# A change to a kernel

A Trainium2 kernel in Tile. Each change is traced through the code before it is run; then its result is given, and at the end why.

## The inputs

From the reference program:

~~~python
D_MODEL = 1024
BATCH = 1
SEQ = 1024
DEPTH = 1
CHUNK = 64
Q_BLOCK = 128
SB_HEAD_DIM = 64
SB_HEADS = D_MODEL // 128
SB_WIDTH = SB_HEADS * SB_HEAD_DIM
SSM_WIDTH = D_MODEL // 2
SSM_GROUP = 16
SSM_GROUPS = SSM_WIDTH // SSM_GROUP
SSM_STATE = 64
N_MEM = 256
XA_HEADS = 4
XA_HEAD_DIM = D_MODEL // XA_HEADS
D_FF = 11 * D_MODEL // 4
CONV_WIDTH = 3
RMS_EPS = 1e-6
IN_WIDTH = 3 * SB_WIDTH + SSM_WIDTH + 2 * D_MODEL
kernel_name = "hybrid_stickbreak_s5_memxattn_convffn"
_drawn_inputs = setup_inputs
def setup_inputs(seed: int = 0) -> dict:
    key = jax.random.key(seed)
    ks = jax.random.split(key, 32)
    L, D, G, P, C = DEPTH, D_MODEL, SSM_GROUPS, SSM_STATE, SSM_GROUP
    gain = lambda k: 1.0 + _normal(k, (L, D), 0.05)
    return {
        "x": _normal(ks[0], (BATCH, SEQ, D), 1.0),
        "mem": _normal(ks[1], (BATCH, N_MEM, D), 1.0),
        "norm_mix_pre": gain(ks[2]),
        "norm_mix_post": gain(ks[3]),
        "w_in": _normal(ks[4], (L, D, IN_WIDTH), D ** -0.5),
        "b_gate": _normal(ks[5], (L, 2 * D), 0.01),
        "ssm_a_re": -0.5 + _normal(ks[6], (L, G, P), 0.01),
        "ssm_a_im": jnp.pi * jnp.arange(P, dtype=jnp.float32)[None, None, :] + _normal(ks[7], (L, G, P), 0.01),
        "ssm_log_dt": jax.random.uniform(ks[8], (L, G), jnp.float32, math.log(1e-3), math.log(1e-1)),
        "ssm_b_re": _normal(ks[9], (L, G, P, C), (2 * C) ** -0.5),
        "ssm_b_im": _normal(ks[10], (L, G, P, C), (2 * C) ** -0.5),
        "ssm_c_re": _normal(ks[11], (L, G, C, P), (2 * P) ** -0.5),
        "ssm_c_im": _normal(ks[12], (L, G, C, P), (2 * P) ** -0.5),
        "ssm_d": _normal(ks[13], (L, SSM_WIDTH), 1.0),
        "ssm_w_glu": _normal(ks[14], (L, SSM_WIDTH, SSM_WIDTH), SSM_WIDTH ** -0.5),
        "ssm_b_glu": _normal(ks[15], (L, SSM_WIDTH), 0.01),
        "w_branch_attn": _normal(ks[16], (L, SB_WIDTH, D), SB_WIDTH ** -0.5),
        "w_branch_ssm": _normal(ks[17], (L, SSM_WIDTH, D), SSM_WIDTH ** -0.5),
        "w_out": _normal(ks[18], (L, D, D), D ** -0.5),
        "norm_xa_pre": gain(ks[19]),
        "norm_xa_post": gain(ks[20]),
        "norm_mem": gain(ks[21]),
        "xa_wq": _normal(ks[22], (L, D, D), D ** -0.5),
        "xa_wk": _normal(ks[23], (L, D, D), D ** -0.5),
        "xa_wv": _normal(ks[24], (L, D, D), D ** -0.5),
        "xa_wo": _normal(ks[25], (L, D, D), D ** -0.5),
        "norm_ffn_pre": gain(ks[26]),
        "norm_ffn_post": gain(ks[27]),
        "ffn_w_up": _normal(ks[28], (L, D, 2 * D_FF), D ** -0.5),
        "ffn_conv_w": _normal(ks[29], (L, CONV_WIDTH, 2 * D_FF), CONV_WIDTH ** -0.5),
        "ffn_conv_b": _normal(ks[30], (L, 2 * D_FF), 0.01),
        "ffn_w_down": _normal(ks[31], (L, D_FF, D), D_FF ** -0.5),
    }
def setup_inputs(seed=0):
    import zlib
    import numpy as np
    out = dict(_drawn_inputs(seed))
    spreads = {}
    factors = {'b_gate': 8.0,
     'ssm_a_re': 64.0,
     'ssm_b_re': 3.708,
     'ssm_b_im': 3.676,
     'ssm_c_re': 3.647,
     'ssm_c_im': 3.682,
     'ssm_b_glu': 33.472,
     'ffn_conv_b': 7.978}
    for name, (base, spread) in spreads.items():
        noise = np.random.default_rng([zlib.crc32(name.encode()), seed]).standard_normal(out[name].shape)
        drawn = base * np.exp(spread * noise) if base else spread * noise
        out[name] = __import__('jax').numpy.asarray(drawn.astype(out[name].dtype))
    for name, factor in factors.items():
        out[name] = (out[name] * factor).astype(out[name].dtype)
    return out
~~~

## The kernel

This version passes the check below. Parts that the changes do not touch are left out, as marked.

~~~python
import math
from contextlib import ExitStack, contextmanager
import concourse.bass as bass
import concourse.tile as tile
from concourse import mybir
from concourse.masks import make_identity
from concourse._compat import with_exitstack
F32 = mybir.dt.float32
F32R = mybir.dt.float32r
BF16 = mybir.dt.bfloat16
AF = mybir.ActivationFunctionType
ALU = mybir.AluOpType
# ... lines 13 to 15 left out
P = 128
S = 1024
D = 1024
KT = D // P
# ... lines 20 to 36 left out
def kernel_body(ctx: ExitStack, tc: tile.TileContext, a: dict, out: bass.AP, dbg=None):
    nc = tc.nc
    V, G, C, T = nc.vector, nc.gpsimd, nc.scalar, nc.tensor
    dma = nc.sync.dma_start
    const = ctx.enter_context(tc.tile_pool(name="const", bufs=1, side="left"))
    wpool = ctx.enter_context(tc.tile_pool(name="wpool", bufs=6, side="left"))
    dpool = ctx.enter_context(tc.tile_pool(name="dpool", bufs=1, space=DRAM))
    ha = ctx.enter_context(tc.tile_pool(name="ha", bufs=4, side="left"))
# ... lines 45 to 50 left out
    x1_d = dpool.tile([KT, P, D], F32, name="x1_d")
    x2_d = dpool.tile([KT, P, D], F32, name="x2_d")
# ... lines 53 to 72 left out
    def banks(**tags):
        outer = dict(psum)
        with tc.tile_pool(name="ps_" + "_".join(tags), bufs=1, space=PSUM, reuse_waits="tile") as pool:
# ... lines 76 to 80 left out
    def ps(tag):
        pool, w, n = psum[tag]
        return pool.tile([P, w], F32, tag=tag, name="ps_" + tag, bufs=n)
# ... lines 84 to 96 left out
    def f(ap):
        return ap.bitcast(F32)
    def wload(src, n=1024, lo=None):
        ws = wpool.tile([P, 1024], F32, tag="ws", name="ws", bufs=WS)
        wl = wpool.tile([P, 1024], F32R, tag="w", name="wl")
        wh = wpool.tile([P, 1024], F32R, tag="w", name="wh")
        dma(ws[:, :n], src)
        C.copy(wh[:, :n], ws[:, :n])
        if lo == "dma":
            C.mul(wl[:, :n], ws[:, :n], -1.0)
            G.dma_start(wl[:, :n], src, accum_op=ALU.add)
            return wh, wl
        (lo or V).tensor_tensor(wl[:, :n], ws[:, :n], f(wh[:, :n]), op=ALU.subtract)
        return wh, wl
    def mm3(acc, sh, sl, mh, ml, first, last):
        T.matmul(acc, sh, mh, start=first, stop=False)
        T.matmul(acc, sh, ml, start=False, stop=False)
        T.matmul(acc, sl, mh, start=False, stop=last)
    def split(dh, dl, src, lo=None):
        C.copy(dh, src)
        (lo or V).tensor_tensor(dl, src, f(dh), op=ALU.subtract)
    def projT_steps(acc, w, nk, hsl):
        wh, wl = w
# ... lines 120 to 123 left out
    def projT(acc, w, nk, hsl):
        drain(projT_steps(acc, w, nk, hsl))
    def projN_steps(acc, chunks, stat, lo=None, order=None, have=None):
        have = {} if have is None else have
        order = order or range(len(chunks))
        for c in order:
            if c not in have:
                have[c] = wload(chunks[c], lo=lo)
            wh, wl = have[c]
            for k2 in range(2):
                k = 2 * c + k2
                for i in range(len(acc)):
                    sh, sl = stat(i, k)
# ... lines 137 to 139 left out
    def projN(acc, chunks, stat, lo=None):
        for _ in projN_steps(acc, chunks, stat, lo):
# ... lines 142 to 146 left out
        def __call__(self, slots=1):
# ... lines 148 to 151 left out
    def pump(steps, n=1):
        for _ in range(n):
            next(steps, None)
    def drain(steps):
        for _ in steps:
            pass
    def rstd_of(pool, ss, two=False):
        r = pool.tile([P, 1], F32, tag="rstd", name="rstd", bufs=3)
        if two:
            V.tensor_tensor(r, ss[:, 0:1], ss[:, 1:2], op=ALU.add)
            V.tensor_scalar(r, r, 1.0 / D, EPS, op0=ALU.mult, op1=ALU.add)
        else:
            V.tensor_scalar(r, ss[:, 0:1], 1.0 / D, EPS, op0=ALU.mult, op1=ALU.add)
        o = pool.tile([P, 1], F32, tag="rstd2", name="rstd2", bufs=3)
        G.tensor_tensor(o, r, mhalf, op=ALU.pow)
        return o
    def norm_rows(pool, xt, xn, gain):
        ss = pool.tile([P, 2], F32, tag="ss", name="ss", bufs=3)
        C.activation(xn, xt, AF.Square, accum_out=ss[:, 0:1])
        r = rstd_of(pool, ss)
        V.scalar_tensor_tensor(xn, xt, r, gain, op0=ALU.mult, op1=ALU.mult)
    def rows_T(tag, xn, put):
        for kk in range(2):
            tp = ps(tag)
            for k in range(4):
                T.transpose(tp[:, k * P:(k + 1) * P], xn[:, (4 * kk + k) * P:(4 * kk + k + 1) * P], ident)
            put(kk, tp.rearrange("p (k t) -> p k t", k=4))
# ... lines 179 to 185 left out
    hT = [[ha.tile([P, 4, S], F32R, tag="ha", name=f"hT{j}{kk}") for kk in range(2)] for j in range(2)]
# ... lines 187 to 191 left out
    ra.enter_context(banks(m=(512, 4), f=(512, 4)))
    pa = ra.enter_context(tc.tile_pool(name="pa", bufs=1, side="right"))
    r0 = ExitStack()
    p0 = r0.enter_context(tc.tile_pool(name="p0", bufs=1, side="right", reuse_waits="tile"))
    gpre = p0.tile([P, D], F32, name="gpre")
    dma(gpre, a["g_mix_pre"].partition_broadcast(P))
    for t in range(KT):
        xt = p0.tile([P, D], F32, tag="xt", name="xt", bufs=4)
        dma(xt, a["x"][t * P:(t + 1) * P, :])
        xn = p0.tile([P, D], F32, tag="xn", name="xn", bufs=2)
# ... lines 202 to 204 left out
    def v_quad(qd, lo=None):
        acc = four("f")
# ... lines 207 to 213 left out
    drain(v_quad(0))
    def gate_early(gi, pool, tag, bufs, lo=G):
# ... lines 216 to 225 left out
        acc = projN(four("mf"[uh]), [a["w_in_N"][1, c] for c in range(4)],
                    lambda i, k: (h_hi(k, slice(4 * uh + i, S, 8)), h_lo(k, slice(4 * uh + i, S, 8))))
# ... lines 228 to 233 left out
    pq = rp.enter_context(tc.tile_pool(name="pq", bufs=1, side="right", reuse_waits="tile"))
# ... lines 235 to 248 left out
    dt, xr, xr8, mag = s32("dt"), s32("xr"), s32("xr8"), s32("mag")
    rho = pa.tile([P, 32], F32, name="rho")
    G.tensor_tensor(dt, ec, ldt, op=ALU.pow)
    V.tensor_tensor(xr, a_re, dt, op=ALU.mult)
    V.tensor_scalar(xr8, xr, 8.0, None, op0=ALU.mult)
    G.tensor_tensor(mag, ec, xr, op=ALU.pow)
    G.tensor_tensor(rho, ec, xr8, op=ALU.pow)
# ... lines 256 to 261 left out
    V.tensor_scalar(nq, nq, MAGIC, None, op0=ALU.add)
# ... lines 263 to 279 left out
    for n in (1, 2, 4):
        sh = [P, 32, n]
# ... lines 282 to 292 left out
    V.tensor_tensor(den, a_re, a_re, op=ALU.mult)
    V.tensor_tensor(t32, a_im, a_im, op=ALU.mult)
    V.tensor_tensor(den, den, t32, op=ALU.add)
    V.reciprocal(inv, den)
    V.tensor_tensor(cr, nr, a_re, op=ALU.mult)
    V.tensor_tensor(t32, ni, a_im, op=ALU.mult)
    V.tensor_tensor(cr, cr, t32, op=ALU.add)
    V.tensor_tensor(cr, cr, inv, op=ALU.mult)
    V.tensor_tensor(ci, ni, a_re, op=ALU.mult)
    V.tensor_tensor(t32, nr, a_im, op=ALU.mult)
    V.tensor_tensor(ci, ci, t32, op=ALU.subtract)
    V.tensor_tensor(ci, ci, inv, op=ALU.mult)
# ... lines 305 to 310 left out
    tx = pq.tile(gc, F32, tag="tmp", name="tx", bufs=2)
    tx2 = pq.tile(gc, F32, tag="tmp", name="tx2", bufs=2)
    crb, cib = bc(cr, 2, gc), bc(ci, 2, gc)
    V.tensor_scalar(tx2, b2, sg, None, op0=ALU.mult)
    V.tensor_tensor(X, b1, crb, op=ALU.mult)
    V.tensor_tensor(tx, tx2, cib, op=ALU.mult)
    V.tensor_tensor(X, X, tx, op=ALU.add)
    V.tensor_tensor(Xs, tx2, crb, op=ALU.mult)
    V.tensor_tensor(tx, b1, cib, op=ALU.mult)
    V.tensor_tensor(Xs, Xs, tx, op=ALU.subtract)
# ... lines 321 to 330 left out
    pb = rs.enter_context(tc.tile_pool(name="pb", bufs=1, side="right"))
    octets = {}
    def ssm_setup(o):
# ... lines 334 to 338 left out
        tb = pb.tile([P, 8, 64], F32, tag="tb", name="tb")
        tb2 = pb.tile([P, 8, 64], F32, tag="tb2", name="tb2")
        for k in range(7):
            n = 1 << k
            sh = [P, 8, n]
# ... lines 344 to 354 left out
        for q in range(2):
            gs = slice(g0 + 4 * q, g0 + 4 * q + 4)
            sh = [P, 4, 8, 16]
# ... lines 358 to 374 left out
    def ssm_front(o, q, fill):
# ... lines 376 to 378 left out
        sh = [P, 4, 8, 16]
# ... lines 380 to 394 left out
        V.tensor_tensor(F1, prb, y1b, op=ALU.mult)
        G.tensor_tensor(tq1, pib, y2b, op=ALU.mult)
        V.tensor_tensor(F1, F1, tq1, op=ALU.add)
        V.tensor_tensor(F2, prb, y2b, op=ALU.mult)
        G.tensor_tensor(tq2, pib, y1b, op=ALU.mult)
        G.tensor_tensor(F2, F2, tq2, op=ALU.subtract)
# ... lines 401 to 419 left out
        G.tensor_tensor(bp, bp, bt, op=ALU.add)
# ... lines 421 to 452 left out
        yield from v_quad(1, lo=V)
        for gi in EARLY_SSM:
            yield from gate_early(gi, pa, "vt", 1, lo=V)
    steps = ssm_fill()
# ... lines 457 to 465 left out
    drain(steps)
    rs.close()
    rg = ExitStack()
    pg = rg.enter_context(tc.tile_pool(name="pg", bufs=1, side="right", reuse_waits="tile"))
# ... lines 470 to 486 left out
    rb.enter_context(banks(z=(512, 3), w=(512, 2), o=(512, 1), f=(512, 2)))
    pat = rb.enter_context(tc.tile_pool(name="pat", bufs=2, side="right", reuse_waits="tile"))
    qk, vo, half = {}, {}, [None]
    def qk_proj(pp):
        Q = [pat.tile([P, S], F32R, tag=f"q{i}", name=f"q{i}") for i in range(2)]
        K = [pat.tile([P, S], F32R, tag=f"k{i}", name=f"k{i}") for i in range(2)]
        kl = [pat.tile([P, S], F32R, tag=f"kl{i}", name=f"kl{i}") for i in range(2)]
        qk[pp] = Q, K, kl
        for idx, hi, scale in ((4 + pp, K, 1.0), (pp, Q, 0.125)):
            w = wload(a["w_in_T"][idx])
            for h in range(2):
# ... lines 498 to 501 left out
                for i in range(2):
                    ln, xl = slice(64 * i, 64 * i + 64), slice(64 - 64 * i, 128 - 64 * i)
                    lo = kl[i][:, sl] if hi is K else ql
# ... lines 505 to 512 left out
    def att_values(pp):
# ... lines 514 to 516 left out
        for hd in range(2):
            vv = pat.tile([P, KT, P], F32R, tag="vv", name="vv")
            m_, x_ = slice(64 * hd, 64 * hd + 64), slice(64 - 64 * hd, 128 - 64 * hd)
            src = v32[:, :, 64 * hd:64 * hd + 64]
# ... lines 521 to 524 left out
    def att_weights(pp, hd, c, fill):
        Q, K, kl = qk[pp]
        ww = []
        for qi in (2 * c, 2 * c + 1):
            nk = (qi + 1) * P
            qs = slice(qi * P, (qi + 1) * P)
# ... lines 531 to 548 left out
    def att_apply(pp, hd, c, ww, fill):
        vv = vo[pp][hd]
        lanes = slice(64 * hd, 64 * hd + 64)
        xl = slice(64 - 64 * hd, 128 - 64 * hd)
        o_ps = ps("o")
        pend_w = []
        def weigh(kp, wth, wtl):
            for kt in (2 * kp, 2 * kp + 1):
                q0 = P if kt == 2 * c + 1 else 0
                for wt in (wth, wtl):
                    T.matmul(o_ps[:, q0:256], vv[:, kt], wt[:, (kt % 2) * 256 + q0:(kt % 2) * 256 + 256],
                             start=(kt == 0 and wt is wth), stop=(kt == 2 * c + 1 and wt is wtl),
                             skip_group_check=True)
        for kp in range(c + 1):
            w_ps = ps("w")
# ... lines 564 to 570 left out
            for sl in ((slice(0, 512),) if kp < c else (slice(0, 256), slice(384, 512))):
                split(wth[:, sl], wtl[:, sl], w_ps[:, sl])
            fill()
            if kp > 0:
                weigh(kp - 1, *pend_w.pop(0))
            pend_w.append((wth, wtl))
        fill()
        weigh(c, *pend_w.pop(0))
# ... lines 579 to 581 left out
        cs_ = slice((c % 2) * 256, (c % 2 + 1) * 256)
        C.copy(oT[lanes, cs_], o_ps[lanes, 0:256])
        V.tensor_copy(ox[xl, cs_], o_ps[xl, 0:256])
        if c % 2:
            dma(ox[lanes, :], ox[xl, :])
            G.tensor_tensor(oT[lanes, :], oT[lanes, :], ox[lanes, :], op=ALU.add)
            dma(oa_d[pp][lanes, (c // 2) * 512:(c // 2 + 1) * 512], oT[lanes, :])
    def att_fill(pp):
        if pp < 3:
            yield from qk_proj(pp + 1)
        for gi in EARLY_ATT[pp]:
            yield from gate_early(gi, pat, "glog", 2)
    steps = qk_proj(0)
    pend = []
    for pp in range(4):
        drain(steps)
        steps = att_fill(pp)
        fill = Fill(steps, 32 * (pp < 3) + 16 * len(EARLY_ATT[pp]), 52)
        att_values(pp)
        for n in range(8):
            pend.append((pp, n // 4, n % 4, att_weights(pp, n // 4, n % 4, fill)))
            if len(pend) == 2:
                att_apply(*pend.pop(0), fill)
    att_apply(*pend.pop(0), fill)
    drain(steps)
    rb.close()
    rm = ExitStack()
    rm.enter_context(banks(f=(512, 6), t=(512, 2)))
    pm = rm.enter_context(tc.tile_pool(name="pm", bufs=1, side="right", reuse_waits="tile"))
    mg = [pm.tile([P, S], F32, name=f"mg{i}") for i in range(KT)]
    rc_ = ExitStack()
    pc = rc_.enter_context(tc.tile_pool(name="pc", bufs=2, side="right", reuse_waits="tile"))
    gates, branch = {}, {}
    early = EARLY_SSM + sum(EARLY_ATT, ())
    def gate(br, d):
# ... lines 617 to 622 left out
        w = wload(a["w_in_T"][8 + gi])
        gates[br, d] = gt = pc.tile([P, S], F32, tag="gt", name="gt", bufs=3)
        for h in range(2):
            sl = slice(h * 512, (h + 1) * 512)
            acc = ps("f")
            projT(acc, w, KT, lambda k: (h_hi(k, sl), h_lo(k, sl)))
            C.activation(gt[:, sl], acc, AF.Sigmoid, bias=bgate[:, gi:gi + 1])
    def branch_in(br):
        oh, ol = [], []
        for i in range(4):
# ... lines 633 to 636 left out
            split(th, tl, o32)
# ... lines 638 to 640 left out
    def merge(br, d):
        oh, ol = branch[br]
        w = wload(a[("w_bs_T", "w_ba_T")[br]][d], 512)
        gt = gates[br, d]
        for h in range(2):
            sl = slice(h * 512, (h + 1) * 512)
            acc = ps("f")
# ... lines 648 to 650 left out
            else:
                V.tensor_tensor(gt[:, sl], acc, gt[:, sl], op=ALU.mult)
                G.tensor_tensor(mg[d][:, sl], mg[d][:, sl], gt[:, sl], op=ALU.add)
    memT = pc.tile([P, 2, KT, 256], F32R, name="memT", bufs=1)
    def mem_norm():
        gme = gain_row(pc, "g_mem")
        for t in range(2):
            xt = pc.tile([P, D], F32, tag="o32", name="xm")
            dma(xt, a["mem"][t * P:(t + 1) * P, :])
            xn = pc.tile([P, D], F32, tag="o32", name="xmn")
            norm_T(pc, "t", xt, xn, gme,
                   lambda kk: (memT[:, 0, 4 * kk:4 * kk + 4, t * P:(t + 1) * P],
                               memT[:, 1, 4 * kk:4 * kk + 4, t * P:(t + 1) * P]))
    def mem_k(m):
        w = wload(a["xa_wk_T"][m])
        acc = ps("t")[:, :256]
        projT(acc, w, KT, lambda k: (memT[:, 0, k, :], memT[:, 1, k, :]))
        kt32 = pc.tile([P, 512], F32, tag="kv", name="kt32")
        C.copy(kt32[:, :256], acc)
        dma(mk_d[:, m, :], kt32[:, :256])
    def mem_v(dh):
        acc = [ps("t"), ps("t")]
        for _ in projN_steps(acc, [a["xa_wv_N"][dh, c] for c in range(4)],
                             lambda i, k: (memT[:, 0, k, i * P:(i + 1) * P], memT[:, 1, k, i * P:(i + 1) * P])):
            yield
        for i in range(2):
            v32 = pc.tile([P, 512], F32, tag="kv", name="mv32")
            C.copy(v32, acc[i])
            dma(mv_d[:, i, dh * 512:(dh + 1) * 512], v32)
# ... lines 680 to 683 left out
    for br in range(2):
        for d in range(KT):
            if d + 2 < KT:
                gate(br, d + 2)
            elif br == 0:
                gate(1, d + 2 - KT)
# ... lines 690 to 692 left out
            else:
                if d % 4 == 0:
                    vs = mem_v(d // 4)
                pump(vs, 4 if d % 4 < 3 else 99)
# ... lines 697 to 699 left out
    hb = ctx.enter_context(tc.tile_pool(name="hb", bufs=4, side="left", reuse_waits="tile"))
    mT = []
    for h in range(2):
        mh = hb.tile([P, KT, 512], F32R, tag="hb", name=f"mh{h}")
        ml = hb.tile([P, KT, 512], F32R, tag="hb", name=f"ml{h}")
        for d in range(KT):
            split(mh[:, d], ml[:, d], mg[d][:, h * 512:(h + 1) * 512])
        mT.append((mh, ml))
    rm.close()
    rps = ExitStack()
    rps.enter_context(banks(m=(512, 6), t=(512, 2)))
    class OutProj:
        def __init__(self, pool, h, oT_, wname, xres, gpost, gpre, xout, put):
            self.__dict__.update(locals())
            self.xn = {}
            self.ys = [pool.tile([P, D], F32, tag="y", name="y", bufs=4) for _ in range(4)]
            self.ss = [pool.tile([P, 2], F32, tag="ss2", name="ss2", bufs=8) for _ in range(4)]
        def steps(self, dh, acc, tiles=range(4), lo=G, order=None, have=None):
            tiles = list(tiles)
            yield from projN_steps(acc, [a[self.wname][dh, c] for c in range(4)],
                                   lambda i, k: (self.oT_[0][:, k, tiles[i] * P:(tiles[i] + 1) * P],
                                                 self.oT_[1][:, k, tiles[i] * P:(tiles[i] + 1) * P]),
                                   lo=lo, order=order, have=have)
            for n, i in enumerate(tiles):
                ysl = self.ys[i][:, dh * 512:(dh + 1) * 512]
                C.activation(ysl, acc[n], AF.Square, accum_out=self.ss[i][:, dh:dh + 1])
                V.tensor_tensor(ysl, acc[n], self.gpost[:, dh * 512:(dh + 1) * 512], op=ALU.mult)
        def mm(self, dh, acc, tiles=range(4), lo=G):
            drain(self.steps(dh, acc, tiles, lo))
        tag, xr, turns, xbufs = "t", "xn", range(4), 2
        def rows(self, i):
            pool, y = self.pool, self.ys[i]
            t = 4 * self.h + i
            xr = pool.tile([P, D], F32, tag=self.xr, name="xr", bufs=self.xbufs)
            dma(xr, self.xres(t))
            r = rstd_of(pool, self.ss[i], two=True)
            V.scalar_tensor_tensor(y, y, r, xr, op0=ALU.mult, op1=ALU.add)
            dma(self.xout(t), y)
            self.xn[i] = xr if self.xr == "xn" else pool.tile([P, D], F32, tag="xn", name="xn", bufs=2)
            norm_rows(pool, y, self.xn[i], self.gpre)
        def turn(self, i):
            rows_T(self.tag, self.xn.pop(i), lambda kk, tp: self.put(i, kk, tp))
        def finish(self):
            for n in range(5):
                if n < 4:
                    self.rows(self.turns[n])
                    yield
                if n > 0:
                    self.turn(self.turns[n - 1])
                    yield
    r5 = ExitStack()
    p5 = r5.enter_context(tc.tile_pool(name="p5", bufs=1, side="right", reuse_waits="tile"))
    gmp = gain_row(p5, "g_mix_post")
    gxp = gain_row(p5, "g_xa_pre")
    h2 = [tuple(ha.tile([P, KT, 512], F32R, tag="ha", name=f"h2{n}{h}") for n in "hl") for h in range(2)]
    def mix_out(h):
        def put(i, kk, tp):
            split(*(d[:, 4 * kk:4 * kk + 4, i * P:(i + 1) * P] for d in h2[h]), tp)
        return OutProj(p5, h, mT[h], "w_out_N", lambda t: a["x"][t * P:(t + 1) * P, :], gmp, gxp,
                       lambda t: x1_d[t], put)
    m0 = mix_out(0)
    m0.mm(0, four("m"))
    m0.mm(1, four("m"))
    m1 = mix_out(1)
    m0.xr = m1.xr = "xr"
    mk = hb.tile([P, 2, KT, 256], F32R, tag="hb", name="mk")
    mv = hb.tile([P, 2, 2, D], F32R, tag="hb", name="mv")
    def mem_load():
        for dst, src in ((mk, mk_d), (mv, mv_d)):
            d3 = dst.rearrange("p s a b -> p s (a b)")
            s2_ = src.rearrange("p a b -> p (a b)")
            for i in range(2):
                sl = slice(i * 1024, (i + 1) * 1024)
                m32 = p5.tile([P, 1024], F32, tag="m32", name="m32", bufs=1)
                dma(m32, s2_[:, sl])
                split(d3[:, 0, sl], d3[:, 1, sl], m32)
                yield
    st, fin, ml = m1.steps(0, four("m")), m0.finish(), mem_load()
    pump(st, 10)
    for _ in range(7):
        pump(fin)
        pump(st, 3)
    drain(st)
    drain(fin)
    st = m1.steps(1, four("m"))
    for _ in range(4):
# ... lines 786 to 792 stand in the diff
            w = wload(a["xa_wq_T"][4 * hp + m], lo=G)
            acc = ps("m")
            yield from projT_steps(acc, w, KT, lambda k: (h2[h][0][:, k, :], h2[h][1][:, k, :]))
            split(qt[:, 0, m], qt[:, 1, m], acc)
    st, fin = xa_q(0, 0), m1.finish()
    pump(fin, 2)
    pump(st, 12)
    for _ in range(6):
        pump(fin)
        pump(st, 4)
    drain(fin)
    drain(st)
    r5.close()
    rps.close()
    rps.enter_context(banks(m=(512, 4), a=(512, 3), t=(512, 1)))
    r6 = ExitStack()
    p6 = r6.enter_context(tc.tile_pool(name="p6", bufs=1, side="right", reuse_waits="tile"))
    gap = gain_row(p6, "g_xa_post")
# ... lines 811 to 816 stand in the diff
        sc = ps("a").rearrange("p (t m) -> p t m", t=2)
        for t in range(2):
            ts_ = slice((2 * tp + t) * P, (2 * tp + t + 1) * P)
            for k in range(2):
                m = 2 * (hd % 2) + k
                mm3(sc[:, t], qt[:, 0, m, ts_], qt[:, 1, m, ts_], mk[:, 0, 2 * hd + k, :], mk[:, 1, 2 * hd + k, :],
                    k == 0, k == 1)
        fill(2)
        mx = p6a.tile([P, 2], F32, tag="mx", name="mx", bufs=2)
        V.reduce_max(mx, sc, axis=AX.X)
        V.tensor_scalar(mx, mx, -1.0 / 16, None, op0=ALU.mult)
        pt = p6a.tile(s3, F32, tag="pt", name="pt", bufs=3)
        sm = p6a.tile([P, 2], F32, tag="sm", name="sm", bufs=2)
        for t in range(2):
            C.activation(pt[:, t], sc[:, t], AF.Exp, bias=mx[:, t:t + 1], scale=1.0 / 16, accum_out=sm[:, t:t + 1])
        V.reciprocal(sm, sm)
# ... lines 833 to 840 stand in the diff
                T.transpose(tr[:, m * 256 + t * P:m * 256 + (t + 1) * P], pt[:, t, m * P:(m + 1) * P], ident)
        ph = p6a.tile(s3, F32R, tag="ph", name="ph", bufs=2)
        pl = p6a.tile(s3, F32R, tag="pl", name="pl", bufs=2)
        split(ph, pl, tr.rearrange("p (m t) -> p m t", m=2))
        fill(2)
        av = ps("a")
        for k in range(2):
# ... lines 848 to 869 stand in the diff
    p6b = r6.enter_context(tc.tile_pool(name="p6b", bufs=1, side="right", reuse_waits="tile"))
    quad = {"S4a": p6b.tile([P, 2, 4, 256], F32R, name="qS4a")}
    def operand(pool, tag, name):
        quad[name] = pool.tile([P, 2, 4, 512], F32R, tag=tag, name="q" + name)
# ... lines 874 to 931 stand in the diff
            self.wv = None
        def load_g(self):
            self.wg = wpool.tile([P, 1024], F32, tag="ws", name="wg", bufs=WS)
            dma(self.wg, a["ffn_up_T"][self.p])
        def load_v(self):
            self.wv = p7.tile([P, 1024], F32, tag="wv", name="wv")
            dma(self.wv, a["ffn_up_T"][NF + self.p])
        def add(self, name, x, y):
            self.t[name] = t = p7.tile([P, 512], F32, tag="tt", name="t" + name, bufs=4)
            V.tensor_tensor(t, x, y, op=ALU.subtract)
            return t
        def load_first(self):
            for n in ("wv", "wg"):
                w = wpool.tile([P, 1024], F32, tag="ws", name=n, bufs=WS)
                setattr(self, n, w)
                dma(w, a["ffn_up_T"][self.p + (NF if n == "wv" else 0)])
        def first(self, *prods):
            bm = {u: wpool.tile([P, 2, 512], F32R, tag="w", name="bm") for u in prods}
# ... lines 950 to 958 stand in the diff
                if u > 4:
                    split(bm[u][:, 0], bm[u][:, 1], self.t[u])
                ops[self.p, u] = bm[u]
        def operand(self, prod):
            bm = wpool.tile([P, 2, 512], F32R, tag="w", name="bm")
            lo_, hi_ = slice(0, 512), slice(512, 1024)
            if prod in (1, 2, 3):
                w, sl, n = {1: (self.wg, lo_, self.p), 2: (self.wg, hi_, self.p), 3: (self.wv, hi_, NF + self.p)}[prod]
                if self.p == 1 and prod < 3:
                    split(bm[:, 0], bm[:, 1], w[:, sl], lo=G)
                    return bm
                C.mul(bm[:, 1], w[:, sl], -1.0)
                G.dma_start(bm[:, 1], a["ffn_up_T"][n][:, sl], accum_op=ALU.add)
                C.copy(bm[:, 0], w[:, sl])
                return bm
            if prod == 5:
                src = self.add("1", self.wv[:, lo_], self.wg[:, lo_])
            elif prod == 6:
                src = self.add("2", self.wv[:, hi_], self.t["1"])
            elif prod == 7:
                src = self.add("3", self.wv[:, hi_], self.wv[:, lo_])
            else:
                if self.p == 0:
                    t2 = f(ops[0, 6])
                    src = self.add("4", self.add("4a", self.wg[:, hi_], t2[:, 0]), t2[:, 1])
                else:
                    src = self.add("4", self.wg[:, hi_], self.t["2"])
            split(bm[:, 0], bm[:, 1], src)
            return bm
    LEFT = {1: "A11", 2: "A12", 3: "S4", 4: "A22", 5: "S1", 6: "S2", 7: "S3"}
    order = []
    for p in range(1, NF):
        order += [(p, 2), (p - 1, 4), (p, 1), (p, 5), (p, 6), (p, 3), (p, 7)]
    order.append((NF - 1, 4))
    pairs = [Pair(p) for p in range(NF)]
    ops, accs, todo = {}, {}, iter(order)
    def prep():
        u = next(todo, None)
        if u is not None:
            ops[u] = pairs[u[0]].operand(u[1])
# ... lines 999 to 1005 stand in the diff
        if prod in (1, 2, 5) and cols.start == 0:
            accs[p, prod] = ps("p")
        whole = accs[p, {1: 1, 6: 1, 7: 1, 4: 1, 2: 2, 5: 5, 3: 5}[prod]]
        acc = whole[:, cols]
        alone = prod in (1, 2, 5) or (p, prod) == (0, 4)
        for k in range(4):
            ks = slice(k * P, (k + 1) * P)
            T.matmul(acc, bm[:, 0, ks], q[:, 0, k, cols], start=alone and k == 0, stop=False,
                     skip_group_check=True)
            T.matmul(acc, bm[:, 0, ks], q[:, 1, k, cols], start=False, stop=False, skip_group_check=True)
            T.matmul(acc, bm[:, 1, ks], q[:, 0, k, cols], start=False, stop=k == 3, skip_group_check=True)
# ... lines 1017 to 1026 stand in the diff
            C.copy(part(block(p, right, b)), src)
        elif first:
            C.copy(part(block(1, right, b)), src)
# ... lines 1030 to 1066 stand in the diff
        product(0, prod, PART[2])
    for right, b in ((0, 0), (1, 0), (1, 1)):
        V.tensor_tensor(block(0, right, b), block(0, right, b), block(1, right, b), op=ALU.add)
    r6.close()
    r7 = ExitStack()
    p7 = r7.enter_context(tc.tile_pool(name="p7", bufs=1, side="right", reuse_waits="tile"))
    pairs[1].load_v()
    cw = p7.tile([P, 4, 2 * NF], F32, name="cw")
    dma(cw, a["ffn_conv"])
    for n in range(LEAD):
        prep()
        if n == 1:
            pairs[2].load_g()
    conv = {}
    g_of = {}
    dr, st_ = {}, {}
    def c_scale(p, right):
        n = NF * right + p
        if right:
            c = p7.tile([P, S], F32, tag="cv", name="cv")
        else:
            c = p7.tile([P, S], F32, tag="cg", name="cg", bufs=3)
        conv[p, right] = c
        C.activation(c, place(p, right), AF.Identity, bias=cw[:, 3, n:n + 1], scale=cw[:, 2, n:n + 1])
    def c_tap(p, right, lag):
        n, c, u = NF * right + p, conv[p, right], place(p, right)
        V.scalar_tensor_tensor(c[:, lag:], u[:, :S - lag], cw[:, 2 - lag, n:n + 1], c[:, lag:],
                               op0=ALU.mult, op1=ALU.add)
    def c_gelu(p):
        C.activation(conv[p, 0], conv[p, 0], AF.Gelu_apprx_tanh)
    def c_mul(p):
        g_of[p] = g = conv.pop((p, 0))
        V.tensor_tensor(g, g, conv.pop((p, 1)), op=ALU.mult)
    def keep(dst, x, y, op):
        t = p7.tile([P, 512], F32, tag="st", name="st", bufs=5)
        V.tensor_tensor(t, x, y, op=op)
        dma(dst, t)
        return t
    def down_left(q, part):
        g0, g1 = g_of[2 * q], g_of[2 * q + 1]
        h0, h1 = slice(0, 512), slice(512, S)
        if part == 0:
            dma(sd[q][1], g1[:, h0])
            dma(sd[q][0], g0[:, h0])
            st_[q] = keep(sd[q][4], g0[:, h1], g1[:, h1], ALU.add)
            keep(sd[q][6], g0[:, h0], g0[:, h1], ALU.subtract)
            dma(sd[q][3], g1[:, h1])
        else:
            s2 = keep(sd[q][5], st_.pop(q), g0[:, h0], ALU.subtract)
            keep(sd[q][2], g1[:, h0], s2, ALU.subtract)
            g_of.pop(2 * q), g_of.pop(2 * q + 1)
    def down_load(q):
        dr[q] = p7.tile([P, 2, D], F32, tag="dr", name="dr")
        for j in range(2):
            dma(dr[q][:, j], a["ffn_down"][2 * q + j])
    def down_right(q, part):
        b = dr[q]
        h0, h1 = slice(0, 512), slice(512, D)
        if part == 0:
            st_["d", q] = keep(td[q][0], b[:, 0, h1], b[:, 0, h0], ALU.subtract)
            keep(td[q][2], b[:, 1, h1], b[:, 0, h1], ALU.subtract)
        else:
            t2 = keep(td[q][1], b[:, 1, h1], st_.pop(("d", q)), ALU.subtract)
            keep(td[q][3], b[:, 1, h0], t2, ALU.subtract)
            dr.pop(q)
    def chores(w, r):
        p, m = w - 1, w - 2
        live, done = 0 <= p < NF, 0 <= m < NF
# ... lines 1135 to 1142 left out
        elif r == 1 and live:
            c_tap(p, 1, 1)
        elif r == 2 and live:
            c_tap(p, 1, 2)
            c_scale(p, 0)
        elif r == 3 and live:
            c_tap(p, 0, 1)
        elif r == 4:
# ... lines 1151 to 1156 left out
        elif r == 5 and live:
            c_gelu(p)
    ring = []
    steps2 = [(prod, q) for prod in (2, 1, 5, 6, 3, 7, 4) for q in range(NF // 2)]
    raws, view = [], []
    def load2():
        prod, q = steps2[len(raws)]
        raw = wpool.tile([P, 2, 512], F32, tag="w", name="raw")
        raws.append(raw)
        h0, h1 = slice(0, 512), slice(512, D)
        dma(raw[:, 0], sd[q][prod - 1])
        dma(raw[:, 1], {1: a["ffn_down"][2 * q][:, h0], 2: a["ffn_down"][2 * q + 1][:, h0],
                        3: a["ffn_down"][2 * q + 1][:, h1], 4: td[q][3], 5: td[q][0], 6: td[q][1], 7: td[q][2]}[prod])
    def ring_add():
        if len(ring) < 6:
            pool, tag = ((ha, "ha"), (hb, "hb"))[len(ring) in (2, 3, 5)]
            ring.append(pool.tile([P, 2, 2, 2, 512], F32R, tag=tag, name="dn"))
    def prep2():
# ... lines 1175 to 1179 left out
        split(v[:, 0], v[:, 1], raws[n])
        raws[n] = None
    def ahead(i):
        for _ in range(2):
            if len(raws) < min(len(steps2), i + AHEAD + 4, 10 if i < 4 else 999):
                load2()
        for _ in range(2):
            if len(view) < min(len(raws), i + AHEAD + 1):
                prep2()
    last = len(order) - 1
    for s in range(last + 1):
# ... lines 1191 to 1199 left out
        product(*order[s])
# ... lines 1201 to 1204 left out
    rps.enter_context(banks(d=(512, 8)))
    bank_b = [ps("d") for _ in range(4)]
    bank_a = [ps("d") for _ in range(4)]
    for _ in range(6):
        ring_add()
    y = [hb.tile([P, 4, D], F32, tag="hb", name="y0"), None]
    h0, h1 = slice(0, 512), slice(512, D)
    def mm_step(acc, v, tiles, first, last):
        for i in tiles:
            sl = slice(i * P, (i + 1) * P)
# ... lines 1215 to 1217 left out
    def out_row(i, t, ss, two):
        xt = p8.tile([P, D], F32, tag="x2t", name="x2t", bufs=3)
        dma(xt, x2_d[t])
        rr = rstd_of(p8, ss, two=two)
        yt = y[t // 4][:, i]
        for sl in ((slice(0, D),) if t < KT - 1 else (h0, h1)):
            V.scalar_tensor_tensor(yt[:, sl], yt[:, sl], rr, xt[:, sl], op0=ALU.mult, op1=ALU.add)
# ... lines 1225 to 1227 left out
    def tail0():
        for i in range(4):
            ss = sums()
            jk = p8.tile([P, D], F32, tag="jk", name="jk", bufs=2)
            C.activation(jk, y[0][:, i], AF.Square, accum_out=ss[:, 0:1])
            V.tensor_tensor(y[0][:, i], y[0][:, i], gfo, op=ALU.mult)
            yield
            out_row(i, i, ss, False)
            yield
    i2, t0 = 0, None
    for prod in (2, 1, 5, 6, 3, 7):
        acc = bank_b if prod in (2, 5, 3) else bank_a
        for k in range(NF // 2):
            ahead(i2)
# ... lines 1242 to 1244 left out
            elif i2 == 1:
                chores(NF, 3)
            elif i2 == 2:
                chores(NF, 4)
                chores(NF, 5)
            elif i2 == 3:
                chores(NF + 1, 0)
            elif i2 == 4:
                chores(NF + 1, 4)
                r7.close()
                r8 = ExitStack()
                p8 = r8.enter_context(tc.tile_pool(name="p8", bufs=1, side="right", reuse_waits="tile"))
                gfo = gain_row(p8, "g_ffn_post")
                y[1] = ha.tile([P, 4, D], F32, tag="ha", name="y1")
            if t0 is not None and k % 2:
                pump(t0, 2)
            mm_step(acc, view[i2], range(4), prod in (2, 1, 5) and k == 0, k == NF // 2 - 1)
            view[i2] = None
            i2 += 1
        for i in range(4):
            if prod == 2:
                C.copy(y[0][:, i, h0], acc[i])
            elif prod == 5:
                C.copy(y[1][:, i, h1], acc[i])
            elif prod == 6:
                C.copy(y[0][:, i, h1], acc[i])
            else:
                dst = {1: y[0][:, i, h0], 3: y[0][:, i, h1], 7: y[1][:, i, h1]}[prod]
                V.tensor_tensor(dst, acc[i], dst, op=ALU.add)
        if prod == 3:
            t0 = tail0()
    drain(t0)
    ss1 = [sums() for _ in range(4)]
    for i in range(4):
        for k in range(NF // 2):
            if i == 0:
                ahead(i2 + k)
            if k == 3 + i and i == 0:
                for j in range(4):
                    jk = p8.tile([P, D], F32, tag="jk", name="jk", bufs=2)
                    C.activation(jk[:, h1], y[1][:, j, h1], AF.Square, accum_out=ss1[j][:, 1:2])
                    V.tensor_tensor(y[1][:, j, h1], y[1][:, j, h1], gfo[:, h1], op=ALU.mult)
            mm_step(bank_a, view[i2 + k], (i,), False, k == NF // 2 - 1)
        jk = p8.tile([P, D], F32, tag="jk", name="jk", bufs=2)
        C.activation(jk[:, h0], bank_a[i], AF.Square, accum_out=ss1[i][:, 0:1])
# ... lines 1290 to 1299 left out
def layout(i):
# ... lines 1301 to 1304 left out
    for dst, src in (("g_mix_pre", "norm_mix_pre"), ("g_mix_post", "norm_mix_post"), ("g_xa_pre", "norm_xa_pre"),
# ... lines 1306 to 1312 left out
    are, aim = i["ssm_a_re"].T, i["ssm_a_im"].T
# ... lines 1314 to 1327 left out
    o["xa_wo_N"] = _tile_N(i["xa_wo"])
# ... lines 1329 to 1346 left out
~~~

## The check

Each version is built for the chip and then run in the instruction-level simulator with its race detector on. The run must end, and the outputs must be finite and agree with the reference within bounds. A version can fail by a data race, a semaphore race, a deadlock, NaN or inf, wrong values, a read of memory that it has not written, or a refusal by the build. The simulator fills memory that was never written with NaN and refuses most reads of bytes that still belong to an earlier tile. Tile gives a tile its slot at its first write; tiles of one tag take their slots in the order in which the code first writes them, while other ready work may be reordered; a deadlock over slots is found when the kernel is built.

## Change 1, to the kernel above

~~~diff
--- before.py
+++ after.py
@@ -786,7 +786,7 @@
         pump(st, 6)
         pump(ml)
     drain(st)
-    q2, o2 = {}, {}
+    q2, o2 = {}, [None] * 4
     def xa_q(h, hp):
         q2[h, hp] = qt = hb.tile([P, 2, 4, 512], F32R, tag="hb", name=f"q2_{h}{hp}")
         for m in range(4):
@@ -811,6 +811,40 @@
     gfp = gain_row(p6, "g_ffn_pre")
     r6a = ExitStack()
     p6a = r6a.enter_context(tc.tile_pool(name="p6a", bufs=1, side="right", reuse_waits="tile"))
+    have, yu, su = {0: {}, 1: {}}, {}, {}
+    def unit(u, tag, plan, los):
+        yu[u] = [p6.tile([P, D], F32, tag="y", name="y", bufs=4) for _ in range(2)]
+        su[u] = [p6.tile([P, 2], F32, tag="ss2", name="ss2", bufs=8) for _ in range(2)]
+        n_lo = 0
+        for dh, *chunks in plan:
+            acc = [ps(tag)[:, :512] for _ in range(2)]
+            for n, c in enumerate(chunks):
+                if c not in have[dh]:
+                    have[dh][c] = wload(a["xa_wo_N"][dh, c], lo=los[n_lo % len(los)])
+                    n_lo += 1
+                wh, wl = have[dh][c]
+                for k2 in range(2):
+                    ds_ = slice(k2 * 512, (k2 + 1) * 512)
+                    for i in range(2):
+                        sh, sl = (o2[u][:, j, 2 * c + k2, i * P:(i + 1) * P] for j in range(2))
+                        mm3(acc[i], sh, sl, wh[:, ds_], wl[:, ds_], n == 0 and k2 == 0, n == 3 and k2 == 1)
+                        yield
+            have[1 - dh].clear()
+            have[dh] = {c: have[dh][c] for c in chunks[1:]}
+            for i in range(2):
+                ysl = yu[u][i][:, dh * 512:(dh + 1) * 512]
+                C.activation(ysl, acc[i], AF.Square, accum_out=su[u][i][:, dh:dh + 1])
+                V.tensor_tensor(ysl, acc[i], gap[:, dh * 512:(dh + 1) * 512], op=ALU.mult)
+    xn_of = {}
+    def rows(u, i):
+        y, t = yu[u][i], 2 * u + i
+        xr = p6.tile([P, D], F32, tag="xn", name="xr", bufs=2)
+        dma(xr, x1_d[t])
+        r = rstd_of(p6, su[u][i], two=True)
+        V.scalar_tensor_tensor(y, y, r, xr, op0=ALU.mult, op1=ALU.add)
+        dma(x2_d[t], y)
+        norm_rows(p6, y, xr, gfp)
+        xn_of[u, i] = xr
     s3 = [P, 2, 256]
     def xa_score(h, hd, tp, fill):
         qt = q2[h, hd // 2]
@@ -833,8 +867,9 @@
         V.tensor_tensor(pt, pt, bc(sm, 2, s3), op=ALU.mult)
         return pt
     def xa_weigh(h, hd, tp, pt, fill):
-        if h not in o2:
-            o2[h] = tuple(ha.tile([P, KT, 512], F32R, tag="ha", name=f"o2{n}{h}") for n in "hl")
+        u = 2 * h + tp
+        if o2[u] is None:
+            o2[u] = ha.tile([P, 2, KT, 256], F32R, tag="ha", name=f"o2{u}")
         tr = ps("a")
         for m in range(2):
             for t in range(2):
@@ -848,22 +883,22 @@
             m = slice((2 * hd + k) * P, (2 * hd + k + 1) * P)
             for i in range(2):
                 mm3(av[:, k * 256:(k + 1) * 256], mv[:, 0, i, m], mv[:, 1, i, m], ph[:, i], pl[:, i], i == 0, i == 1)
-        qs = slice(tp * 256, (tp + 1) * 256)
-        split(o2[h][0][:, 2 * hd:2 * hd + 2, qs], o2[h][1][:, 2 * hd:2 * hd + 2, qs],
-              av.rearrange("p (m t) -> p m t", m=2))
+        ms = slice(2 * hd, 2 * hd + 2)
+        split(o2[u][:, 0, ms], o2[u][:, 1, ms], av.rearrange("p (m t) -> p m t", m=2))
     ahead = {0: (0, 1), 4: (1, 0), 8: (1, 1)}
     pend = []
     steps = iter(())
     for n, (h, hd, tp) in enumerate((h, hd, tp) for h in range(2) for hd in range(4) for tp in range(2)):
         if n % 4 == 0:
             drain(steps)
-            steps = xa_q(*ahead[n]) if n in ahead else iter(())
+            steps = xa_q(*ahead[n]) if n in ahead else unit(0, "m", ((0, 0, 1, 2, 3), (1, 0, 1, 2, 3)), (V,))
             fill = Fill(steps, 32, 16)
         pend.append((h, hd, tp, xa_score(h, hd, tp, fill)))
         if len(pend) == 3:
             xa_weigh(*pend.pop(0), fill)
     for u in pend:
         xa_weigh(*u, fill)
+    drain(steps)
     r6a.close()
     rps.close()
     rps.enter_context(banks(p=(512, 6), t=(512, 2)))
@@ -874,58 +909,54 @@
     def hl(name, c):
         q = quad["S4a" if name == "S4" and c < 2 else name]
         return [q[:, j, :, c * P:(c + 1) * P] for j in range(2)]
-    def tmp(tag):
-        return p6b.tile([P, 4, P], F32, tag=tag, name=tag)
-    r11, r21 = {}, {}
-    def put(h):
-        def go(i, kk, tp):
-            c = 2 * h + i % 2
-            if i < 2:
-                split(*hl(("A11", "A12")[kk], c), tp)
+    def spare(u, i, n):
+        return yu[u][i][:, n * 512:(n + 1) * 512].rearrange("p (k t) -> p k t", k=4)
+    late = {}
+    def turn(u, i):
+        r11, r, t, t3 = spare(u, 0, 0), spare(u, 1, 0), spare(u, 1, 1), spare(u, 0, 1)
+        def put(kk, tp):
+            if i == 0:
                 if kk == 0:
-                    r11[c] = tmp("r11")
-                    C.copy(r11[c], tp)
-                return
-            if kk == 0:
-                r21[c] = r = tmp("r")
+                    C.copy(r11, tp)
+                    late[u] = lambda: split(*hl("A11", u), r11)
+                    if "A11" in quad:
+                        late.pop(u)()
+                else:
+                    split(*hl("A12", u), tp)
+            elif kk == 0:
                 C.copy(r, tp)
-                t = tmp("t")
-                V.tensor_tensor(t, r11[c], tp, op=ALU.subtract)
-                split(*hl("S3", c), t)
-                return
-            r = r21.pop(c)
-            V.tensor_tensor(r, tp, r, op=ALU.add)
-            t = tmp("t")
-            V.tensor_tensor(t, r, r11.pop(c), op=ALU.subtract)
-            split(*hl("S1", c), r)
-            split(*hl("S2", c), t)
-            ah, al = hl("A12", c)
-            V.tensor_tensor(t, f(ah), t, op=ALU.subtract)
-            V.tensor_tensor(t, t, f(al), op=ALU.add)
-            split(*hl("S4", c), t)
-            split(*hl("A22", c), tp)
-        return go
-    def xa_out(h, o):
-        u = OutProj(p6, h, o, "xa_wo_N", lambda t: x1_d[t], gap, gfp, lambda t: x2_d[t], put(h))
-        u.turns = (0, 2, 1, 3)
-        return u
-    def pbanks(n):
-        return [ps("p") for _ in range(n)]
-    a0 = xa_out(0, o2[0])
-    a0.mm(0, pbanks(4), lo=V)
-    a0.mm(1, pbanks(4), lo=V)
-    operand(ha, "ha", "A12")
-    operand(ha, "ha", "A11")
+                V.tensor_tensor(t3, r11, tp, op=ALU.subtract)
+            else:
+                V.tensor_tensor(r, tp, r, op=ALU.add)
+                V.tensor_tensor(t, r, r11, op=ALU.subtract)
+                split(*hl("S1", u), r)
+                split(*hl("S2", u), t)
+                ah, al = hl("A12", u)
+                V.tensor_tensor(t, f(ah), t, op=ALU.subtract)
+                V.tensor_tensor(t, t, f(al), op=ALU.add)
+                split(*hl("S4", u), t)
+                split(*hl("S3", u), t3)
+                split(*hl("A22", u), tp)
+        rows_T("t", xn_of.pop((u, i)), put)
     for n in ("S1", "S2", "S3", "A22"):
         operand(hb, "hb", n)
-    a1 = xa_out(1, o2[1])
-    st, fin = a1.steps(0, pbanks(4)), a0.finish()
-    pump(st, 10)
-    for _ in range(7):
-        pump(fin)
-        pump(st, 3)
-    drain(st)
-    drain(fin)
+    operand(ha, "ha", "A12")
+    by_hand = ctx.enter_context(ExitStack())
+    by_hand.enter_context(tc.manual_schedule(engines={mybir.EngineType.PE}))
+    def paced(st, *work):
+        for n, go in work:
+            pump(st, n)
+            go()
+        drain(st)
+    BACK, ON = (1, 1, 2, 3, 0), (0, 0, 1, 2, 3)
+    paced(unit(1, "p", (BACK, ON), (V,)), (1, lambda: rows(0, 0)), (10, lambda: rows(0, 1)),
+          (4, lambda: turn(0, 0)), (8, lambda: turn(0, 1)))
+    operand(ha, "ha", "A11")
+    late.pop(0)()
+    BACK, ON = (0, 1, 2, 3, 0), (1, 0, 1, 2, 3)
+    paced(unit(2, "p", (BACK, ON), (V, G)), (1, lambda: rows(1, 0)), (10, lambda: rows(1, 1)),
+          (4, lambda: turn(1, 0)), (8, lambda: turn(1, 1)))
+    operand(ha, "ha", "S4")
     class Pair:
         def __init__(self, p):
             self.p, self.t = p, {}
@@ -950,9 +981,9 @@
             b11, b21, b12, b22 = (w[:, sl] for w in (self.wg, self.wv) for sl in (slice(0, 512), slice(512, 1024)))
             for u in prods:
                 if u < 4:
-                    split(bm[u][:, 0], bm[u][:, 1], {1: b11, 2: b21, 3: b22}[u], lo=V if u == 3 else G)
+                    split(bm[u][:, 0], bm[u][:, 1], {1: b11, 2: b21, 3: b22}[u])
                     continue
-                src = self.t[u] = tmp("t" if u == 6 else "r").rearrange("p k t -> p (k t)")
+                src = self.t[u] = p6b.tile([P, 512], F32, tag=f"t{u}", name="tb", bufs=1)
                 x, y_ = {5: (b12, b11), 6: (b22, self.t.get(5)), 7: (b22, b12)}[u]
                 V.tensor_tensor(src, x, y_, op=ALU.subtract)
             for u in prods:
@@ -999,7 +1030,7 @@
     def place(p, right):
         return uu[:, 2 * (p % 2) + right]
     def block(p, right, b):
-        return place(p, right).rearrange("p (h b t) -> p h b t", h=2, b=2)[:, :, b]
+        return place(p, right).rearrange("p (c b t) -> p c b t", c=4, b=2)[:, :, b]
     FULL = slice(0, 512)
     def product(p, prod, cols=FULL):
         bm, q = ops[p, prod], quad["S4a" if prod == 3 and cols.stop == 256 else LEFT[prod]]
@@ -1017,10 +1048,8 @@
         right, b = {1: (0, 0), 2: (0, 0), 3: (1, 0), 6: (1, 0), 5: (1, 1), 7: (1, 1), 4: (0, 1)}[prod]
         first = p == 0 and prod != 4
         def part(x):
-            if cols == FULL:
-                return x
-            return x[:, cols.start // 256, cols.start % 256:cols.start % 256 + cols.stop - cols.start]
-        src = acc.rearrange("p (h t) -> p h t", h=2) if cols == FULL else acc
+            return x[:, cols.start // P:cols.stop // P]
+        src = acc.rearrange("p (c t) -> p c t", t=P)
         if (p, prod) == (0, 4):
             V.tensor_tensor(block(0, 0, 1), src, block(1, 1, 1), op=ALU.add)
         elif prod in (2, 5, 6, 4):
@@ -1030,37 +1059,35 @@
         else:
             dst = block(p, right, b)
             V.tensor_tensor(dst, src, dst, op=ALU.add)
-    have = {}
-    drain(a1.steps(1, pbanks(2), (0, 2), have=have))
-    have.pop(0)
-    st = a1.steps(1, pbanks(2), (1, 3), order=(1, 2, 3, 0), have=have)
-    a1.rows(0)
+    BACK, ON = (1, 1, 2, 3, 0), (0, 0, 1, 2, 3)
+    st = unit(3, "p", (BACK, ON), (V, G))
+    pump(st, 1)
+    rows(2, 0)
+    pump(st, 10)
+    rows(2, 1)
     pump(st, 4)
-    have[0] = wload(a["xa_wo_N"][1, 0], lo=G)
+    turn(2, 0)
+    pump(st, 8)
+    turn(2, 1)
+    pump(st, 1)
     pairs[0].load_first()
-    a1.rows(2)
-    pump(st, 4)
     pairs[0].first(1, 2)
     pump(st, 4)
     pairs[0].first(5, 6)
-    a1.turn(0)
     drain(st)
-    operand(ha, "ha", "S4")
     uu = ha.tile([P, 4, S], F32, tag="ha", name="uu")
+    rows(3, 0)
+    rows(3, 1)
     pairs[0].first(3, 7)
-    a1.turn(2)
-    a1.rows(1)
     PART = (slice(0, 256), slice(256, 384), slice(384, 512))
+    for prod in (1, 2, 5, 6, 3, 7):
+        product(0, prod, PART[0])
+    turn(3, 0)
     for n, prod in enumerate((1, 2, 5, 6, 3, 7)):
-        product(0, prod, PART[0])
-        if n == 1:
-            a1.rows(3)
-        if n == 3:
-            a1.turn(1)
-    for prod in (1, 2, 5, 6, 3, 7):
         product(0, prod, PART[1])
+        if n == 2:
+            turn(3, 1)
     pairs[1].load_g()
-    a1.turn(3)
     for j in range(2):
         dma(f(quad["S4"][:, j, :, 0:256]), f(quad["S4a"][:, j]))
     for prod in (1, 2, 5, 6, 3, 7):
~~~

### Trace

1. The diff in order.
 - `o2` becomes a list of four, one per 256-token unit.
 - `unit` and `rows` are added: pool `p6` tags `y` (4), `ss2` (8), `xn` (2); weights through `wload` (tags `ws`, `w`); PSUM tag `m` or `p`.
 - `xa_weigh` writes `ha` tiles `[P, 2, KT, 256]`.
 - `unit(0)` fills the attention loop from n = 12, with a `drain(steps)` at its end.
 - `tmp`, `put`, `xa_out` are replaced by `spare`, `late`, `turn`, `paced`; PE gets `manual_schedule`; units 1 and 2 run; `A12`, `A11`, `S4` are declared at new places.
 - `first` uses tags `t5`, `t6`, `t7` in `p6b`.
 - `block`, `part`, `src` use c = 4, b = 2.
 - Unit 3 is interleaved with `load_first`, `first` and the partial products of pair 0.

2. `ha`, four slots of 16 KiB. `o2[0]` and `o2[1]` are first written at n = 2 and 3, into the slots of h2[0], whose last reader is `xa_q(0, 1)`, drained at n = 4. `o2[2]` and `o2[3]` come at n = 10 and 11, after h2[1], whose reader `xa_q(1, 1)` is drained at n = 12. No matmul of those projections depends on `o2`. Then `A12` follows unit 0, `A11` unit 1, `S4` unit 2, `uu` unit 3, each after the drain that ends the readers of one `o2` tile. `late.pop(0)()` runs after `A11` is declared, so the name exists.

3. `hb`: `S1`, `S2`, `S3`, `A22` take the slots of `mk`, `mv`, `q2_10`, `q2_11`, all last read in the attention loop. First writes follow in turn(0, 1), in the order S1, S2, S3, A22. This closes.

4. Values: top and bottom blocks. Unit u covers row tiles 2u (top) and 2u + 1 (bottom), and column block c = u. `block` now takes tokens 256c + 128b, which agrees. For PART the ranges are c = 0:2, 2:3, 3:4, and `src` has 2, 1, 1 groups of 128. `S4` for u < 2 goes to `S4a`, otherwise to `S4`. The formulas for S1 to S4 are unchanged. Does `spare` overwrite live data? r11 and t3 are the halves of `yu[u][0]`, r and t those of `yu[u][1]`; both rows of u precede turn(u, 0). The first half of `yu[0][0]` is read by `late` before unit 2 asks for its `y` slots. No fault here.

5. `mm3` in `unit`: start at n = 0, k2 = 0, stop at n = 3, k2 = 1; one bank per accumulator, two per dh. With `m` = 4 or `p` = 6 banks that suffices. Unit 0 reads `o2[0]`, finished by the weigh at n = 8, before n = 12.

6. `w`, six slots, three weight pairs. Unit 0 ends with `have[1]` = {1, 2, 3}. Unit 1 reuses these, loads (1, 0), then loads (0, 0..3) and ends with `have[0]` = {1, 2, 3}. Unit 2 reuses those, loads (0, 0), then (1, 0..3), and `have[0].clear()` empties dh 0. Unit 3 reuses (1, 1..3), loads (1, 0), and then must load all four chunks of dh 0 itself.

7. Unit 3 counted. Each chunk gives 2 · 2 = 4 yields, each dh 16. The pumps before `pairs[0].load_first()` are 1 + 10 + 4 + 8 + 1 = 24. Yields 17 to 20 are chunk 0 of dh 0, 21 to 24 chunk 1. So chunks 2 and 3 are loaded at pumps 25 and 29, which come after `load_first` and `first(1, 2)`.

 In `w` the first writes then run: bm1, bm2, pair (0, 2), bm5, bm6, pair (0, 3), bm3, bm7. With slots taken from a free pool, (0, 3) can use the slots of (0, 2) once its matmuls end, and bm3, bm7 those of (0, 3). The `w` tag alone closes.

8. Does `ws` close as well? `load_first` takes two `ws` tiles, wv then wg. wv is read last by `first(3, 7)` (b22, b12); wg is read last by `self.add("4a", self.wg[:, hi_], t2[:, 0])` in the preparation of (0, 4), later still. Between them, pumps 25 and 29 run `wload`, each with `ws = wpool.tile(..., tag="ws", bufs=WS)` written by `dma(ws[:, :n], src)`. So a third `ws` slot is needed while both are held. The line that sets `WS` is left out, so its value must come from space.

9. The space while `p7` is open, with `wpool`, `ha`, `hb` still open. Per partition, in bytes: ha 4 · 16384 = 65536; hb 65536; w 6 · 4096 = 24576; sum 155648. p7: cg 3 · 4096 = 12288; cv 4096; wv 4096; tt 4 · 2048 = 8192; st 5 · 2048 = 10240; dr 8192; cw 4 · 44 · 4 = 704; sum 47808. Together 203456. The Trainium skill's SBUF page gives 224 KiB less 16 KiB of descriptor scratch, about 208 KiB = 212992, usable. The remainder is 9536 bytes, before constants. Two `ws` slots are 8192 and fit; three are 12288 and do not. The kernel that passes has this same p7, so WS is at most 2.

 WS = 1 is excluded: `load_first` takes wv and wg from tag `ws`, and the subtraction for t5 in `first(5, 6)` (b12, b11) reads both in one instruction. WS = 2 also matches `if n == 1: pairs[2].load_g()`, placed just after preparation n = 1, (0, 4), lets go of pair 0's wg.

10. With WS = 2, the cycle:
 - The DMA into the `ws` of chunk (0, 2) waits for a slot held by wv or wg of pair 0.
 - wv is let go only after `split(bm[3]...)` in `first(3, 7)` has read b22.
 - bm3 is a `w` tile whose first write comes after those of pairs (0, 2) and (0, 3), as tiles of one tag are first written in code order.
 - The `wh` of (0, 2) is written by `C.copy(wh[:, :n], ws[:, :n])`, which needs the waiting DMA.
 - wg is let go later than wv, behind products that PE issues after unit 3.

 No reordering helps: the `w` order and the data dependence close the ring by themselves, even without the PE pin.

11. Did the removed code have this cycle? It called `have[0] = wload(a["xa_wo_N"][1, 0], lo=G)` before `pairs[0].load_first()`, and its remaining chunks 1, 2, 3 were already in `have`. The next `ws` request was `pairs[1].load_g()`, after `first(3, 7)` had freed wv. Two slots sufficed there; the new interleaving has lost that order.

12. Remaining places. Tags `t5`, `t6`, `t7` are 3 · 2048 bytes, as r11, r, t were. t5 is written before t6 reads it. The `xn` tag holds two rows, popped by both turns before the next `rows`. DRAM `x2_d` is written before `spare` overwrites y, an ordering Tile tracks.

13. The only fault found is the slot cycle between `ws` and `w` in unit 3. It does not depend on timing, and it would be met when the kernel is built. It rests on WS = 2, derived from the space sum and the passing order. Forecast: a deadlock over slots.

Verdict before the run: it deadlocks (chance of passing: 9 in 100).

### Result

The version deadlocked.

~~~text
DeadlockException: Deadlock detected!
Tile ws_9820 (needed by I-9823, InstDMACopy from kernel.py::103) is waiting for a slot of tag 'ws' (without tag= or offset=, a tile's tag is its name) of pool 'wpool' (bufs=2); all of that tag's slots are held by wg_9812, wv_9810.
If the tiles on a line above must be live at the same time, raise bufs= for their tag or give some of them another tag.
  line 1370, in kernel: with tile.TileContext(nc) as tc:
~~~

## Trying a fix

Step 10 already found this ring, on the counts of steps 7 to 9: bufs=2 confirms `WS`, `wv_9810` and `wg_9812` are the tiles of `load_first`, and `ws_9820`, filled at kernel.py::103, is the staging tile of chunk (0, 2). A repair must request chunks (0, 2) and (0, 3) before `load_first`.

~~~diff
--- before.py
+++ after.py
@@ -1070,5 +1070,5 @@
     pump(st, 8)
     turn(2, 1)
-    pump(st, 1)
+    pump(st, 6)
     pairs[0].load_first()
     pairs[0].first(1, 2)
~~~

The pumps before `load_first` become 1 + 10 + 4 + 8 + 6 = 29, and pump 29 loads the last chunk. No `ws` request then stands between `load_first` and `first(3, 7)`. In `w` the three last weight pairs fill six slots, and bm1, bm2, bm5, bm6, bm3, bm7 take them as the matmuls end. No tile is added. The remaining risk is a second fault hidden behind the deadlock, in the pinned PE order or in left-out lines. Chance of passing: 82 in 100.

The patched version passed the check.

The run confirms that asking for all of unit 3's chunks before `load_first` removes the deadlock, and that no second fault was hidden; the patched version was not run on a chip. The patch cures the fault for the check. It gives up some interleaving: after `load_first` 3 yields of unit 3 remain instead of 8, all spent before `first(5, 6)`. The message does not name the chunk, but the code does: `load_first` alone makes a `wv` tile of tag `ws`, and the next tile of that tag after its two is that of chunk (0, 2). The sentence that a repair must request both chunks before `load_first` is too strong: the message also offers another tag for some of the tiles, which was not tried. No other place needs mending.

## Why change 1 failed

Tiles of one tag are first written in the order of the code, and a held slot is given on only after its holder's last use, here a read. With both staging slots held, the next load can get one only if the last reader of at least one holder does not depend on that load. Both depended on it here: `first(3, 7)` for `wv`, through the `w` tile `bm[3]`, and for `wg` the read in `add("4a", ...)`, which also takes `ops[0, 6]`, a `w` tile that `first(5, 6)` writes after the pair of (0, 2). Before the change, the last `wload` stood ahead of `load_first`, and the remaining chunks were already in `have`.

On a chip. The build stops while the instructions are being ordered, so no program exists and nothing reaches a chip.

The trace in hindsight. Steps 7, 8 and 10 decided it: the count of pumps, two `ws` slots held, and `w` order closing the ring. Step 9 rested on the left-out `WS` line; its sum, 203456 bytes with 9536 over, recounts, and the printed `bufs=2` confirms its conclusion.

Step 3 is false in "all last read in the attention loop": `mv` is last read by the two `xa_weigh` calls of `for u in pend`, after that loop. The verdict is untouched.

Step 10's "behind products" for `wg` is unproven. Either freed slot would serve the DMA, so both holders must be blocked, and the `w` order suffices to block `wg` without the products. Step 11 holds. The forecast of a single fault was borne out: the patched version, which moves only the pump count, passed.

To carry over. When a change spreads weight loads through a paced generator, count the yields to find which loads fall after another user has taken the staging tag's slots, and check whether the last reads of all the tiles that hold the slots need such a load, directly or through a tile that another tag's first-write order puts behind it. One holder that can be let go without it is enough for that load to get a slot.
